# A change to a kernel

A Trainium2 kernel in Tile. Each change is traced through the code before it is run; then its result is given, and at the end why.

## The inputs

From the reference program:

~~~python
D_MODEL = 1024
BATCH = 1
SEQ = 1024
DEPTH = 2
GRID_W = 64
CTX_LEN = 256
HEAD_DIM = 64
SWA_HEADS = 6
SWA_KV_HEADS = 2
WINDOW = 128
GLB_HEADS = 6
GLB_KV_HEADS = 2
MLA_HEADS = 4
MLA_NOPE_DIM = 64
MLA_ROPE_DIM = 32
MLA_V_DIM = 64
MLA_Q_RANK = 256
MLA_KV_RANK = 128
MIX_WIDTH = (SWA_HEADS + GLB_HEADS) * HEAD_DIM + MLA_HEADS * MLA_V_DIM
BLOCK = 128
ROPE_THETA = 10000.0
N_EXPERTS = 16
N_GROUPS = 4
EXPERTS_PER_GROUP = N_EXPERTS // N_GROUPS
TOPK_GROUPS = 1
GROUP_SCORE_TOPK = 2
TOP_K = 2
D_EXPERT = 512
D_SHARED = 512
MOE_BLOCK = 128
EPS = 1e-6
NEG_INF = -1e30
IN_SPLIT_SIZES = (SWA_HEADS * HEAD_DIM, SWA_KV_HEADS * HEAD_DIM, SWA_KV_HEADS * HEAD_DIM,
                  GLB_HEADS * HEAD_DIM, GLB_KV_HEADS * HEAD_DIM, GLB_KV_HEADS * HEAD_DIM,
                  MLA_Q_RANK, MLA_KV_RANK, MLA_ROPE_DIM)
IN_WIDTH = sum(IN_SPLIT_SIZES)
IN_SPLIT_POINTS = tuple(int(p) for p in np.cumsum(IN_SPLIT_SIZES)[:-1])
_drawn_inputs = setup_inputs
def setup_inputs(seed: int = 0) -> dict:
    key = jax.random.key(seed)
    ks = jax.random.split(key, 26)
    L, D, E = DEPTH, D_MODEL, N_EXPERTS
    def nrm(k, shape, s):
        return jax.random.normal(k, shape, jnp.float32) * s
    return {
        "x": nrm(ks[0], (BATCH, SEQ, D), 1.0),
        "c": nrm(ks[1], (BATCH, D), 1.0),
        "ctx": nrm(ks[2], (BATCH, CTX_LEN, D), 1.0),
        "c_ctx": nrm(ks[3], (D,), 1.0),
        "w_mod": nrm(ks[4], (L, D, 6 * D), 0.5 * D ** -0.5),
        "b_mod": nrm(ks[5], (L, 6 * D), 0.02),
        "norm_mix_g": 1.0 + nrm(ks[6], (L, D), 0.1),
        "norm_ffn_g": 1.0 + nrm(ks[7], (L, D), 0.1),
        "w_in": nrm(ks[8], (L, D, IN_WIDTH), D ** -0.5),
        "w_out": nrm(ks[9], (L, MIX_WIDTH, D), MIX_WIDTH ** -0.5),
        "swa_sink": nrm(ks[10], (L, SWA_HEADS), 0.5),
        "glb_q_gain": 1.0 + nrm(ks[11], (L, HEAD_DIM), 0.1),
        "glb_k_gain": 1.0 + nrm(ks[12], (L, HEAD_DIM), 0.1),
        "mla_q_gain": 1.0 + nrm(ks[13], (L, MLA_Q_RANK), 0.1),
        "mla_w_uq": nrm(ks[14], (L, MLA_Q_RANK, MLA_HEADS * (MLA_NOPE_DIM + MLA_ROPE_DIM)), MLA_Q_RANK ** -0.5),
        "mla_kv_gain": 1.0 + nrm(ks[15], (L, MLA_KV_RANK), 0.1),
        "mla_w_ukv": nrm(ks[16], (L, MLA_KV_RANK, MLA_HEADS * (MLA_NOPE_DIM + MLA_V_DIM)), MLA_KV_RANK ** -0.5),
        "router_w": nrm(ks[17], (D, E), D ** -0.5),
        "router_bias": nrm(ks[18], (E,), 0.01),
        "exp_w_gate": nrm(ks[19], (L, E, D, D_EXPERT), D ** -0.5),
        "exp_w_up": nrm(ks[20], (L, E, D, D_EXPERT), D ** -0.5),
        "exp_w_down": nrm(ks[21], (L, E, D_EXPERT, D), D_EXPERT ** -0.5),
        "shr_w_gate": nrm(ks[22], (L, D, D_SHARED), D ** -0.5),
        "shr_w_up": nrm(ks[23], (L, D, D_SHARED), D ** -0.5),
        "shr_w_down": nrm(ks[24], (L, D_SHARED, D), D_SHARED ** -0.5),
        "final_norm_g": 1.0 + nrm(ks[25], (D,), 0.1),
    }
def setup_inputs(seed=0):
    import zlib
    import numpy as np
    out = dict(_drawn_inputs(seed))
    spreads = {}
    factors = {'swa_sink': 8.0, 'glb_q_gain': 5.028, 'glb_k_gain': 6.778, 'mla_q_gain': 4.125}
    for name, (base, spread) in spreads.items():
        noise = np.random.default_rng([zlib.crc32(name.encode()), seed]).standard_normal(out[name].shape)
        drawn = base * np.exp(spread * noise) if base else spread * noise
        out[name] = __import__('jax').numpy.asarray(drawn.astype(out[name].dtype))
    for name, factor in factors.items():
        out[name] = (out[name] * factor).astype(out[name].dtype)
    return out
~~~

## The kernel

This version passes the check below. Parts that the changes do not touch are left out, as marked.

~~~python
from contextlib import ExitStack
import numpy as np
import concourse.bass as bass
import concourse.tile as tile
from concourse import mybir
F32 = mybir.dt.float32
F32R = mybir.dt.float32r
BF16 = mybir.dt.bfloat16
I32 = mybir.dt.int32
AF = mybir.ActivationFunctionType
OP = mybir.AluOpType
AX = mybir.AxisListType
ET = mybir.EngineType
PSUM = bass.MemoryType.PSUM
DRAM = bass.MemoryType.DRAM
P = 128
D = 1024
KD = D // P
DEPTH = 2
NB = 10
NCB = 2
T = NB * P
CTX = NCB * P
E = 16
CAP = 256
OVF = 18
NSLOT = E * CAP + OVF * P
IN_W = 1696
GRP = ((0, 448), (448, 896), (896, 1280), (1280, 1696))
EPS = 1e-6
NEG = -1e30
MLA_SCALE = 96.0 ** -0.5
PBUF = 10
RING = 8
MW = 256
RAWS = 4
_CONST = (("ident", 128), ("rot", 1536), ("mask", 640),
# ... lines 38 to 42 left out
CW = _o
def host_consts():
# ... lines 45 to 58 left out
    c["iota"] = np.tile(np.arange(E), (128, 1))
    c["key16"] = np.tile(E - np.arange(E), (128, 1))
    c["key4"] = np.tile(4 - np.arange(4), (128, 1))
    c["lev"] = np.tile(128.0 * np.arange(8), (128, 1))
    c["blk"] = np.tile(np.arange(OVF), (128, 1))
# ... lines 64 to 79 left out
class Net:
    def __init__(self, tc, I, out, dbg=None):
        self.tc, self.nc, self.I, self.out, self.dbg = tc, tc.nc, I, out, dbg or {}
        self.es = ExitStack()
    def pool(self, es, name, bufs=1, space=None):
        kw = {} if space is None else {"space": space}
        if space is None or space == PSUM:
            kw["reuse_waits"] = "tile"
        return es.enter_context(self.tc.tile_pool(name=name, bufs=bufs, **kw))
    def t(self, pool, tag, shape, dt=F32, bufs=None):
        kw = {} if bufs is None else {"bufs": bufs}
        return pool.tile(list(shape), dt, name=tag, tag=tag, **kw)
    def split(self, hi, lo, src):
        self.nc.scalar.copy(hi, src)
        self.nc.vector.tensor_tensor(lo, src, hi.bitcast(F32), op=OP.subtract)
    def mm3(self, ps, ah, al, bh, bl, start, stop):
        mm = self.nc.tensor.matmul
        mm(ps, ah, bh, start=start, stop=False)
        mm(ps, ah, bl, start=False, stop=False)
        mm(ps, al, bh, start=False, stop=stop)
    def rinv(self, pool, ss, n, w=1, tag="ri"):
        nc = self.nc
        ms = self.t(pool, tag + "m", [P, w])
        nc.vector.tensor_scalar(ms[:], ss, 1.0 / n, EPS, op0=OP.mult, op1=OP.add)
        r = self.t(pool, tag, [P, w])
        nc.gpsimd.tensor_tensor(r[:], ms[:], self.mhalf[:, 0:1].to_broadcast([P, w]), op=OP.pow)
        return r
    def const(self, pool, first, last):
        a, b = COFF[first][0], COFF[last][1]
        t = self.t(pool, "c_" + first, [P, b - a])
        self.nc.sync.dma_start(t[:], self.I["consts"][:, a:b])
        for n, (x, y) in COFF.items():
            if a <= x and y <= b:
                self.c[n] = t[:, x - a:y - a]
        return t
    def setup(self):
        nc, I = self.nc, self.I
# ... lines 117 to 130 left out
        self.sel = self.t(cp, "selr", [P, 2], F32R)
        nc.scalar.copy(self.sel[:], c2[:, 128:130])
        self.trib = self.t(cp, "trib", [P, P], BF16)
        nc.scalar.copy(self.trib[:], c2[:, 0:128])
        self.oneb = self.t(cp, "oneb", [P, P], BF16)
        nc.vector.memset(self.oneb[:], 1.0)
        self.scT = self.t(cp, "scT", [P, KD, 32])
        nc.vector.memset(self.scT[:], 0.0)
        craw = self.t(tp, "craw", [P, 2, KD])
        nc.scalar.dma_start(craw[:, 0], I["c"].rearrange("o (k p) -> p (o k)", p=P))
        nc.scalar.dma_start(craw[:, 1], I["c_ctx"].rearrange("(k p) -> p k", p=P))
        nc.scalar.activation(self.scT[:, :, 0], craw[:, 0], AF.Silu)
        nc.scalar.activation(self.scT[:, :, 1], craw[:, 1], AF.Silu)
        self.rw = self.t(cp, "rw", [P, KD, 32], F32R)
        rraw = self.t(tp, "rraw", [P, KD, E])
# ... lines 146 to 148 left out
        self.rb = self.t(cp, "rb", [P, E])
        nc.scalar.dma_start(self.rb[:], I["router_bias"].partition_broadcast(P))
        self.mod = [[self.dr.tile([2, D], F32, name=f"mod{l}_{s}", tag=f"mod{l}_{s}") for s in range(6)]
                    for l in range(DEPTH)]
        d = lambda n, s, dt=F32: self.dr.tile(s, dt, name=n, tag=n)
# ... lines 154 to 156 left out
        for l in range(DEPTH):
            self.S.append(dict(
                q=d(f"q{l}", [2, 6, P, T]), k=d(f"k{l}", [2, 2, P, T]),
                v=d(f"v{l}", [8, P, NB, P]), mq=d(f"mq{l}", [2, 4, 96, T]), mk=d(f"mk{l}", [2, 4, 96, T]),
                x=[d(f"x{l}_{b}", [P, D], F32) for b in range(NB)],
                h2=self.h2, xs=[d(f"xs{l}_{b}", [P, D], F32) for b in range(NB)],
                ys=self.ys, tok=d(f"tok{l}", [NSLOT, 1], F32)))
    def mod_steps(self, pool, ps, l, c0, wtile, q):
        nc, I = self.nc, self.I
        W = MW
        st = {}
        def load():
            w = st["w"] = wtile()
            src = I["w_mod"][l, :, c0:c0 + W].rearrange("(k p) n -> p k n", p=P)
            nc.sync.dma_start(w[:, 0:4], src[:, 0:4])
            nc.sync.dma_start(w[:, 4:8], src[:, 4:8])
        def first():
            m = st["m"] = ps("m1")
            for k in range(KD):
                j = 32 * (k % 4)
                nc.tensor.matmul(m[j:j + 32, 0:W], self.scT[:, k, :], st["w"][:, k, :], start=(k < 4), stop=(k >= 4))
            hl = st["hl"] = self.t(pool, "mhl", [P, 2, W], F32R, bufs=1)
            self.split(hl[:, 0], hl[:, 1], m[:, 0:W])
        def second():
            m2, hl = ps("m2"), st["hl"]
            nc.tensor.matmul(m2[0:2, 0:W], self.sel[:], hl[:, 0], start=True, stop=False)
            nc.tensor.matmul(m2[0:2, 0:W], self.sel[:], hl[:, 1], start=False, stop=True)
            row = self.t(pool, "mrow", [2, 3, W], bufs=2)
            q.dma_start(row[:, 0], I["b_mod"][l, c0:c0 + W].partition_broadcast(2))
            seg, at = divmod(c0, D)
            if seg in (1, 4):
                g = I["norm_mix_g" if seg == 1 else "norm_ffn_g"][l, at:at + W]
                q.dma_start(row[:, 2], g.partition_broadcast(2))
            nc.vector.tensor_tensor(row[:, 1], m2[0:2, 0:W], row[:, 0], op=OP.add)
            if seg in (1, 4):
                nc.vector.scalar_tensor_tensor(row[:, 1], row[:, 1], 1.0, row[:, 2], op0=OP.add, op1=OP.mult)
            q.dma_start(self.mod[l][seg][:, at:at + W], row[:, 1])
        return load, first, second
    def first_mods(self, pool, hp, ps, st):
        nc, I = self.nc, self.I
        W, n = MW, D // MW
        A, B = st["A"], st["B"] = self.t(hp, "A", [P, D]), self.t(hp, "B", [P, D])
        selb = self.t(pool, "selb", [P, 2, P], F32R)
        nc.scalar.copy(selb[:], self.sel[:].bitcast(F32)[:, :, None].to_broadcast([P, 2, P]))
        todo = [(seg, i * W) for seg in (1, 0) for i in range(n)]
        ld = []
        def load():
            if len(ld) == len(todo):
                return
            seg, at = todo[len(ld)]
            c0 = seg * D + at
            w = self.t(pool, "wmod", [P, KD, W], bufs=3)
            src = I["w_mod"][0, :, c0:c0 + W].rearrange("(k p) n -> p k n", p=P)
            nc.sync.dma_start(w[:, 0:4], src[:, 0:4])
            nc.sync.dma_start(w[:, 4:8], src[:, 4:8])
            r = self.t(pool, "brow", [P, 2, W], bufs=3)
            nc.scalar.dma_start(r[:, 0], I["b_mod"][0, c0:c0 + W].partition_broadcast(P))
            if seg:
                nc.scalar.dma_start(r[:, 1], I["norm_mix_g"][0, at:at + W].partition_broadcast(P))
            ld.append((w, r))
        for i in range(3):
            load()
        for i, (seg, at) in enumerate(todo):
            w, r = ld[i]
            m = ps("m1")
            for k in range(KD):
                j = 32 * (k % 4)
                nc.tensor.matmul(m[j:j + 32, 0:W], self.scT[:, k, :], w[:, k, :], start=(k < 4), stop=(k >= 4))
            hl = self.t(hp, "mhl", [P, 2, W], F32R, bufs=1)
            self.split(hl[:, 0], hl[:, 1], m[:, 0:W])
            m2 = ps("m2")
            mt = self.t(pool, "mt", [P, W], bufs=2)
            for s, dst in ((1, (A if seg else B)[:, at:at + W]), (0, mt[:])):
                o = m2[:, s * W:(s + 1) * W]
                for z in range(2):
                    nc.tensor.matmul(o, selb[:, s], hl[:, z], start=(z == 0), stop=(z == 1))
                nc.vector.tensor_tensor(dst, o, r[:, 0], op=OP.add)
                if seg:
                    nc.vector.scalar_tensor_tensor(dst, dst, 1.0, r[:, 1], op0=OP.add, op1=OP.mult)
            load()
            nc.gpsimd.dma_start(self.mod[0][seg][0:1, at:at + W], mt[0:1, :])
    def mrow(self, pool, tag, l, seg, s, bufs=1):
        t = self.t(pool, tag, [P, D], bufs=bufs)
        self.nc.scalar.dma_start(t[:], self.mod[l][seg][s, :].partition_broadcast(P))
        return t
    def norm_r(self, pool, x, h):
        ss = self.t(pool, "ss", [P, 1], bufs=2)
        self.nc.scalar.activation(h[:], x, AF.Square, accum_out=ss[:])
        return self.rinv(pool, ss[:], D)
    def norm_mod(self, x, r, A, B, h):
        nc = self.nc
        nc.vector.scalar_tensor_tensor(h[:], x, r[:], A, op0=OP.mult, op1=OP.mult)
        nc.vector.tensor_tensor(h[:], h[:], B, op=OP.add)
    def transp8(self, hT, h, ps):
        nc = self.nc
        for g in range(2):
            tp = ps(self, "tp", [P, 4, P])
            for j in range(4):
                k = 4 * g + j
                nc.tensor.transpose(tp[:, j], h[:, k * P:(k + 1) * P], self.ident)
            self.split(hT[:, 0, 4 * g:4 * g + 4], hT[:, 1, 4 * g:4 * g + 4], tp[:])
    def gather(self, pool, l, b, bufs=1):
        nc, S = self.nc, self.S[l]
        x = self.t(pool, "x", [P, D], bufs=bufs)
        nc.sync.dma_start(x[:], S["xs"][b])
        y = []
        for j in range(2):
            y.append(self.t(pool, f"y{j}", [P, D], bufs=bufs))
            nc.gpsimd.indirect_dma_start(
                out=y[j][:], out_offset=None, in_=S["ys"][:, :],
                in_offset=bass.IndirectOffsetOnAxis(ap=self.slot[:, b, j:j + 1], axis=0))
        return x, *y
    def combine(self, l, b, x, y0, y1, gate, pool=False):
        nc = self.nc
        e = nc.gpsimd if pool else nc.vector
        nc.scalar.mul(y0[:], y0[:], self.wts[:, b, 0:1])
        nc.vector.scalar_tensor_tensor(y1[:], y1[:], self.wts[:, b, 1:2], y0[:], op0=OP.mult, op1=OP.add)
        e.tensor_tensor(y1[:], y1[:], gate[:], op=OP.mult)
    def rope(self, out, src, C, Sg, tmp, n, nf):
        nc = self.nc
        d = 4 * nf
        cb = C.rearrange("p (o d) -> p o d", o=1).to_broadcast([P, n, d])
        s5 = src.rearrange("p n (h a f) -> p n h a f", h=2, a=2)
        t5 = tmp.rearrange("p n (h a f) -> p n h a f", h=2, a=2)
        g5 = Sg.rearrange("p (o h a f) -> p o h a f", o=1, h=2, a=2)
        for a in range(2):
            nc.vector.tensor_tensor(t5[:, :, :, a], s5[:, :, :, 1 - a],
                                    g5[:, :, :, a].to_broadcast([P, n, 2, nf]), op=OP.mult)
        nc.vector.tensor_tensor(out, src, cb, op=OP.mult)
        nc.vector.tensor_tensor(out, out, tmp, op=OP.add)
    def qkv(self, l):
        es = ExitStack()
        with es:
            self.projections(l, es)
    def projections(self, l, es):
        nc, I, tc = self.nc, self.I, self.tc
        S = self.S[l]
        pp = self.pool(es, "qkvp", space=PSUM)
        PSB = {"tp": 2, "qkv": 4, "aux": 2}
# ... lines 296 to 298 left out
        hp = self.pool(es, "qkvh")
        psm = lambda tag: self.t(pp, {"m1": "tp", "m2": "aux"}[tag], [P, 512], bufs=2)
        st = {}
        if l == 0:
# ... lines 303 to 307 left out
        wh, wl = {}, {}
        for g, (a, b) in enumerate(GRP):
            for kh in range(2):
                w = b - a
# ... lines 312 to 318 left out
        raw = raw_()[:, 0:768].rearrange("p (k n) -> p k n", k=2)
# ... lines 320 to 322 left out
        raw = raw_()[:, 0:512]
        nc.sync.dma_start(raw, I["mla_w_ukv"][l])
        self.split(ukv[:, 0], ukv[:, 1], raw)
        gq = self.t(hp, "gq", [P, 2, 64])
        nc.scalar.dma_start(gq[:, 0], I["glb_q_gain"][l].partition_broadcast(P))
        nc.scalar.dma_start(gq[:, 1], I["glb_k_gain"][l].partition_broadcast(P))
        nc.vector.tensor_scalar(gq[:, 0], gq[:, 0], 0.125, None, op0=OP.mult)
        gm = self.t(hp, "gm", [P, 384])
        nc.scalar.dma_start(gm[:, 0:256], I["mla_q_gain"][l].partition_broadcast(P))
        nc.scalar.dma_start(gm[:, 256:384], I["mla_kv_gain"][l].partition_broadcast(P))
        def fetch(b):
            lat = b >= NCB
# ... lines 335 to 346 left out
        def fronts(b, f):
            x, A, B = f[0], f[-2], f[-1]
            d = {}
            def one():
                if l:
                    self.combine(l - 1, b, *f[:4], pool=b > 0)
            def two():
                if l:
                    nc.vector.tensor_tensor(x[:], x[:], f[2][:], op=OP.add)
                    if b >= NCB:
                        nc.sync.dma_start(S["x"][b], x[:])
                d["h"] = f[1] if l else self.t(hp, "h", [P, D], bufs=1)
                d["r"] = self.norm_r(hp, x[:], d["h"])
            def three():
                self.norm_mod(x[:], d["r"], A[:], B[:], d["h"])
            hT = [None, None]
            def trans(g):
                t = hT[g] = self.t(hp, f"hT{g}", [P, 2, 4, P], F32R, bufs=1)
                tp = ps(self, "tp", [P, 4, P])
                for j in range(4):
                    k = 4 * g + j
                    nc.tensor.transpose(tp[:, j], d["h"][:, k * P:(k + 1) * P], self.ident)
                self.split(t[:, 0], t[:, 1], tp[:])
            return hT, (one, two, three, lambda: trans(0), lambda: trans(1))
        def product(b, g, hT, half, pt=None):
            kv_only = l == DEPTH - 1 and b < NCB
            a = (384, 0, 128, 256)[g] if kv_only else 0
            c = (448, 192, 384, 416)[g] if kv_only else GRP[g][1] - GRP[g][0]
            if pt is None:
                pt = ps(self, "qkv", [P, 512])
            for j in range(4):
                i = half
                self.mm3(pt[:, a:c], hT[i][:, 0, j], hT[i][:, 1, j], wh[g, i][:, j, a:c], wl[g, i][:, j, a:c],
                         i + j == 0, i * j == 3)
            return pt
        mods = []
        if l == 0:
            wt = lambda: raw_().rearrange("p (k n) -> p k n", k=KD)
            n = 6 * D // MW
            mods = [self.mod_steps(hp, psm, i // n, i % n * MW, wt, nc.sync) for i in range(2 * D // MW, 2 * n)]
        nmods = len(mods)
        done = {"load": 0, "first": 0}
        def mod_slot():
            i = done["first"]
            if i > nmods or not nmods:
                return
            while done["load"] < min(i + 2, nmods):
                mods[done["load"]][0]()
                done["load"] += 1
            if i:
                mods[i - 1][2]()
            if i < nmods:
                mods[i][1]()
            done["first"] += 1
        with tc.manual_schedule(engines={ET.PE, ET.Activation, ET.DVE, ET.Pool}):
            hT, fr = fronts(0, fetch(0))
# ... lines 403 to 406 left out
            for b in range(NB + 1):
# ... lines 408 to 432 left out
                if b + 2 < NB:
                    nxt = fetch(b + 2)
            while nmods and done["first"] <= nmods:
                mod_slot()
    def block_qkv(self, hp, ps, l, b, uq, ukv, gq, gm):
# ... lines 438 to 440 left out
        j = b - NCB
        blk = slice(b * P, (b + 1) * P)
        Rr = self.t(hp, "Rr", [P, 16, 64], bufs=2)
        VS = self.t(hp, "VS", [P, 8, 2, 64], F32R, bufs=2)
# ... lines 445 to 451 left out
        if lat:
            rot = self.t(hp, "rot", [P, 192], bufs=2)
            at = COFF["rot"][0] + 192 * j
            nc.scalar.dma_start(rot[:], self.I["consts"][:, at:at + 192])
            c64, s64, c32, s32 = rot[:, 0:64], rot[:, 64:128], rot[:, 128:160], rot[:, 160:192]
        def evA(p):
            if not kv_only:
                nc.scalar.mul(Rr[:, 0:6], v3(p, 0, 6), 0.125)
            nc.scalar.copy(Rr[:, 6:7], v3(p, 384, 1))
        def evB(p):
            nc.scalar.copy(Rr[:, 7:8], v3(p, 0, 1))
            if not kv_only:
                nc.scalar.copy(Rr[:, 8:12], v3(p, 192, 4))
            self.split(VS[:, 0:2, 0], VS[:, 0:2, 1], v3(p, 64, 2))
        def evC(p):
            if not kv_only:
                nc.scalar.copy(Rr[:, 12:16], v3(p, 0, 4))
            else:
                nc.scalar.copy(Rr[:, 14:16], v3(p, 128, 2))
            self.split(VS[:, 2:4, 0], VS[:, 2:4, 1], v3(p, 256, 2))
        def evD(p):
# ... lines 473 to 476 left out
            if not kv_only:
                nc.scalar.activation(lt[:, 0:256], p[:, 0:256], AF.Square, scale=0.0625, accum_out=s2[:, 0:1])
            nc.scalar.copy(kr[:, 0:1], p[:, 384:416].rearrange("p (o d) -> p o d", o=1))
            z = k0 // 2
            r2 = self.rinv(hp, s2[:, z:2], 1, 2 - z, "r2")
# ... lines 482 to 486 left out
        def rope_swa():
            if lat:
                q0 = 6 if kv_only else 0
                self.rope(Rr[:, q0:8], Rr[:, q0:8], c64,
                          s64, tmp()[:, q0:8], 8 - q0, 16)
        def tables():
            gt = d["gt"] = self.t(hp, "gt", [P, 2, 2, 64], bufs=1)
            if lat:
                for qk in range(2):
                    gsw = gq[:, qk].rearrange("p (h a f) -> p h a f", h=2, a=2)
                    nc.gpsimd.tensor_tensor(gt[:, qk, 0], c64, gq[:, qk], op=OP.mult)
                    s4 = s64.rearrange("p (h a f) -> p h a f", h=2, a=2)
                    o4 = gt[:, qk, 1].rearrange("p (h a f) -> p h a f", h=2, a=2)
                    for a in range(2):
                        nc.gpsimd.tensor_tensor(o4[:, :, a], s4[:, :, a], gsw[:, :, 1 - a], op=OP.mult)
        def glb1():
            Rt = d["Rt"] = tmp()
            nc.scalar.activation(Rt[:, g0:16], Rr[:, g0:16], AF.Square)
            sg = self.t(hp, "sg", [P, 8], bufs=2)
            nc.vector.tensor_reduce(sg[:, 0:ng], Rt[:, g0:16], axis=AX.X, op=OP.add)
            d["rg"] = self.rinv(hp, sg[:, 0:ng], 64, ng, "rg")
        def glb2():
# ... lines 509 to 515 left out
            MK = d["MK"] = self.t(hp, "MK", [P, 4, 96], bufs=1)
# ... lines 517 to 527 left out
        def latT():
            lt = d["lt"]
            t = d["latT"] = self.t(hp, "sT", [P, 2, 4, P], F32R, bufs=2)
            tp = ps(self, "aux", [P, 4, P])
            for k in range(k0, 3):
                nc.tensor.transpose(tp[:, k], lt[:, k * P:(k + 1) * P], self.ident)
            self.split(t[:, 0, k0:3], t[:, 1, k0:3], tp[:, k0:3])
        def mla():
            latT = d["latT"]
            MK = d["MK"]
            MQ = d["MQ"] = self.t(hp, "MQ", [P, 4, 96], bufs=1)
# ... lines 539 to 546 left out
            if not kv_only:
# ... lines 548 to 553 left out
                else:
                    nc.scalar.mul(MQ[:], pq3, MLA_SCALE)
            nc.scalar.copy(MK[:, :, 0:64], pk3[:, :, 0:64])
            self.split(VS[:, 4:8, 0], VS[:, 4:8, 1], pk3[:, :, 64:128])
            nc.sync.dma_start(S["v"][:, :, b, :].rearrange("h p d -> p h d"),
                              VS[:].rearrange("p h s d -> p h (s d)").bitcast(F32))
        def spill(dst, n, r, srcs):
            HT = self.t(hp, "sT", [P, 2, 4, P], F32R, bufs=2)[0:r]
            tp = ps(self, "aux", [P, 4, P])
            for a, src in enumerate(srcs):
                nc.tensor.transpose(tp[0:r, a], src, self.ident)
            self.split(HT[:, 0, 0:n], HT[:, 1, 0:n], tp[0:r, 0:n])
            for z in range(2):
                nc.sync.dma_start(dst[z].rearrange("h p t -> p h t"), HT[:, z, 0:n].bitcast(F32))
        pair = lambda h: Rr[:, h:h + 2].rearrange("p n d -> p (n d)")
        def q(i):
            if not kv_only:
                spill(S["q"][:, 3 * i:3 * i + 3, :, blk], 3, P, [pair(8 * i + 2 * a) for a in range(3)])
        def k():
            spill(S["k"][:, :, :, blk], 2, P, [pair(6), pair(14)])
        def mq():
            if not kv_only:
                spill(S["mq"][:, :, :, blk], 4, 96, [d["MQ"][:, a] for a in range(4)])
        def mk():
            spill(S["mk"][:, :, :, blk], 4, 96, [d["MK"][:, a] for a in range(4)])
        return {"ev": (evA, evB, evC, evD), "rope": lambda: (rope_swa(), tables()),
                "late": ((glb1,), (latT, glb2), (mla,), (lambda: q(0),), (mk,), (lambda: q(1),), (mq,), (k,))}
    def attention(self, l, yT):
        nc, I = self.nc, self.I
        S = self.S[l]
        es = ExitStack()
        with es:
# ... lines 586 to 590 left out
            sk = self.t(ap, "sink", [P, 2, 6])
            nc.sync.dma_start(sk[:, 0], I["swa_sink"][l].partition_broadcast(P))
            nc.vector.tensor_scalar(sk[:, 1], sk[:, 0], -1.0, None, op0=OP.mult)
            self.const(ap, "mask", "mask")
            self.prods = []
            units = [(h, r) for h in range(16) for r in [(2, 6), (6, 10)]]
            loaded = {}
            def load(h):
                if h < 16 and h not in loaded:
                    loaded[h] = self.load_head(ap, l, h, loaded.get(h - 1))
            pend = []
            with self.tc.manual_schedule(engines={ET.PE, ET.Activation, ET.DVE, ET.Pool}):
                todo = []
                lag = []
                if l < DEPTH - 1:
                    L = self.load_ctx(ap, l, 0)
                    py = {}
                    for h in range(16):
# ... lines 609 to 611 left out
                        if h == 12:
                            load(0)
                        q, kt = self.ctx_head(ap, pp, yT, h, L, sk, py)
                        self.tick(q, pend, [todo.pop(0)] if h > 1 else [])
                        todo.append(kt)
                        if h in (5, 11):
                            L = nxt
                else:
                    load(0)
                for n in range(len(units) + 3):
                    qs = []
                    if n < len(units):
                        h, r = units[n]
                        load(h + 1)
                        Pd = {}
                        qs = [self.softmax(ap, pp, l, h, qb, loaded[h], Pd, sk) for qb in range(*r)]
                    parts = len(qs) or 1
                    done = 0
                    LAG = 3 if n < len(units) and units[n][0] < 6 else 2
                    for i in range(parts):
                        if i == min(LAG, parts - 1) and n >= 1:
                            left = todo[done:]
                            todo = left + lag
                            done = 0
                            lag = []
                        q = qs[i] if qs else None
                        k = len(todo) - done
                        m = -(-k // (parts + LAG - i)) if i >= LAG else -(-k // (LAG - i))
                        if not qs:
                            m = k
                        self.tick(q, pend, todo[done:done + m])
                        done += m
                    todo = todo[done:]
                    if n < len(units):
                        lag = self.pv(ap, pp, yT, h, r, loaded[h], Pd)
                    if l == 0 and n in (14, 16, 18, 20):
# ... lines 648 to 653 left out
    def tick(self, q, pend, kts):
# ... lines 655 to 673 left out
        if q:
            q["exp"]()
            pend.append(q["norm"])
    def load_head(self, ap, l, h, old):
        nc, S = self.nc, self.S[l]
        L = dict(old) if old else {}
        if h < 12:
            g = h // 6
            kv = (h % 6) // 3
            if h % 3 == 0:
                K = self.t(ap, "K", [P, 2, T], F32R, bufs=2)
                r = slice(64 * kv, 64 * kv + 64)
                nc.sync.dma_start(K[0:64, 0].bitcast(F32), S["k"][0, g, r])
                nc.sync.dma_start(K[64:128, 0].bitcast(F32), S["k"][0, g, r])
                nc.sync.dma_start(K[0:64, 1].bitcast(F32), S["k"][1, g, r])
                V = self.t(ap, "V", [P, NB, P], F32R, bufs=2)
                nc.sync.dma_start(V[:].bitcast(F32), S["v"][2 * g + kv])
                L["K"], L["V"] = K, V
            Q = self.t(ap, "Q", [P, 2, T], F32R, bufs=2)
            a = CTX if l == DEPTH - 1 else 0
            u = slice(64 * (h % 2), 64 * (h % 2) + 64)
            for z in range(2):
                nc.sync.dma_start(Q[64 * z:64 * z + 64, 0, a:].bitcast(F32), S["q"][z, h // 2, u, a:])
            L["Q"] = Q
        else:
            m = h - 12
            K = self.t(ap, "K", [P, 2, T], F32R, bufs=2)
            Q = self.t(ap, "Q", [P, 2, T], F32R, bufs=2)
# ... lines 702 to 705 left out
            V = self.t(ap, "V", [P, NB, P], F32R, bufs=2)
            nc.sync.dma_start(V[:].bitcast(F32), S["v"][4 + m])
            L = {"K": K, "Q": Q, "V": V}
        return L
    def load_ctx(self, ap, l, g):
# ... lines 711 to 713 left out
        K = flat(self.t(ap, "K", [P, 2, T], F32R, bufs=2))
        Q = flat(self.t(ap, "Q", [P, 2, T], F32R, bufs=2))
        V = flat(self.t(ap, "V", [P, NB, P], F32R, bufs=2))
        t = slice(0, CTX)
        if g < 2:
            nk = 2
            K = K[:, 0:4 * CTX].rearrange("p (v z t) -> p v z t", v=2, z=2)
            Q = Q[:, 0:6 * CTX].rearrange("p (h t) -> p h t", t=CTX)
# ... lines 722 to 728 left out
        else:
            nk = 4
            K = K[:, 0:8 * CTX].rearrange("p (v z t) -> p v z t", v=4, z=2)
            Q = Q[:, 0:8 * CTX].rearrange("p (v z t) -> p v z t", v=4, z=2)
# ... lines 733 to 735 left out
        V = V[:, 0:nk * CTX].rearrange("p (v b d) -> p v b d", v=nk, b=NCB)
        dma(V.bitcast(F32), S["v"][2 * g:2 * g + nk, :, 0:NCB].rearrange("v p b d -> p v b d"))
        return K, Q, V
    def ctx_head(self, ap, pp, yT, h, L, sk, py):
        nc = self.nc
        K, Q, V = L
# ... lines 742 to 744 left out
        def sl():
            mm = nc.tensor.matmul
            pl = self.t(pp, "sl", [P, 1024], bufs=2)
            d["l"] = pl[:, 0:2 * CTX].rearrange("p (b k) -> p b k", b=NCB)
            st = d["st"] = self.t(ap, "st", [P, 12], bufs=4)
            for b in range(NCB):
                dst, qs = d["l"][:, b], slice(b * P, b * P + P)
                if mla:
                    self.mm3(dst, Q[0:96, u, 0, qs], Q[0:96, u, 1, qs], K[0:96, u, 0], K[0:96, u, 1], True, True)
                else:
                    mm(dst, Q[:, h % 6, qs], K[:, u, 0], start=True, stop=False)
                    mm(dst, Q[0:64, h % 6, qs], K[0:64, u, 1], start=False, stop=True)
            nc.vector.tensor_reduce(st[:, 0:2], d["l"], axis=AX.X, op=OP.max, negate=True)
            if swa:
                nc.vector.tensor_tensor(st[:, 0:2], st[:, 0:2], sk[:, 1, h:h + 1].to_broadcast([P, 2]), op=OP.min)
        def exp():
            st = d["st"]
            p = d["p"] = self.t(ap, "P", [P, T], bufs=PBUF)[:, 0:2 * CTX].rearrange("p (b k) -> p b k", b=NCB)
            for b in range(NCB):
                nc.scalar.activation(p[:, b], d["l"][:, b], AF.Exp, bias=st[:, b:b + 1], scale=1.0,
                                     accum_out=st[:, 2 + b:3 + b])
            if swa:
                nc.scalar.activation(st[:, 4:6], st[:, 0:2], AF.Exp, bias=sk[:, 0, h:h + 1], scale=1.0)
        def norm():
            st, p = d["st"], d["p"]
            if swa:
                nc.vector.tensor_tensor(st[:, 2:4], st[:, 2:4], st[:, 4:6], op=OP.add)
            nc.vector.reciprocal(st[:, 6:8], st[:, 2:4])
            nc.gpsimd.tensor_tensor(p, p, st[:, 6:8, None].to_broadcast([P, NCB, CTX]), op=OP.mult)
        def trans():
            tp = d["tp"] = self.t(pp, "tp", [P, 4, P], bufs=2)
            for kb in range(NCB):
                for b in range(NCB):
                    nc.tensor.transpose(tp[:, NCB * kb + b], d["p"][:, b, kb * P:kb * P + P], self.ident)
        def split():
            pt = d["pt"] = self.t(ap, "pt", [P, 2, 4, P], F32R, bufs=4)
            self.split(pt[:, 0], pt[:, 1], d["tp"][:])
        def prod():
# ... lines 783 to 786 left out
            for kb in range(NCB):
                for i in range(2):
                    nc.tensor.matmul(o, V[:, u, kb], d["pt"][:, i, NCB * kb:NCB * kb + NCB],
                                     start=(kb + i == 0), stop=(kb + i == 2))
            if z:
                yt = self.t(ap, "yt", [64, 2, 512], bufs=2)
                nc.scalar.copy(yt[:, 0], py[0][0:64])
                nc.vector.tensor_copy(yt[:, 1], py[0][64:128])
                for a in range(2):
                    c = slice(a * CTX, (a + 1) * CTX)
                    nc.gpsimd.tensor_tensor(yT[64 * a:64 * a + 64, h // 2, 0:CTX], yt[:, 0, c], yt[:, 1, c], op=OP.add)
        def pv():
            self.prods.append(prod)
            if len(self.prods) > 2:
                self.prods.pop(0)()
        no = lambda: None
        return {"sl": sl, "sc": no, "mx": no, "exp": exp, "norm": norm}, dict(t=trans, split=split, pv=pv)
    def softmax(self, ap, pp, l, h, qb, L, Pd, sk):
        nc = self.nc
        K, Q = L["K"], L["Q"]
        qs = slice(qb * P, (qb + 1) * P)
        swa = h < 6
        mla = h >= 12
# ... lines 810 to 814 left out
        d = {}
        def score(dst, a, b):
            mm = nc.tensor.matmul
            if mla:
                self.mm3(dst, Q[0:96, 0, qs], Q[0:96, 1, qs], K[0:96, 0, a:b], K[0:96, 1, a:b], True, True)
            else:
                mm(dst, Q[:, 0, qs], K[:, 0, a:b], start=True, stop=False)
                mm(dst, Q[0:64, 0, qs], K[0:64, 1, a:b], start=False, stop=True)
        w = CTX + nl
        def swa_score():
# ... lines 825 to 838 left out
            init = sk[:, 1, h:h + 1]
            for i, (a, b, m) in enumerate(mk):
                nc.vector.tensor_tensor_reduce(sm[:, a:b], pl[:, a:b], mask[:, m:m + b - a], -1.0, init,
                                               OP.add, OP.min, st[:, i:i + 1])
                init = st[:, i:i + 1]
            d["nm"] = init
        def sl():
            if swa:
                return swa_score()
            st = d["st"] = self.t(ap, "st", [P, 12], bufs=4)
            pl = self.t(pp, "sl", [P, 1024], bufs=2)
            for a in range(k0, k1, 512):
                b = min(a + 512, k1)
                score(pl[:, a - k0:b - k0], a, b)
            nc.vector.tensor_reduce(st[:, 1:2], pl[:, 0:nl], axis=AX.X, op=OP.max)
            d["l"] = pl[:, 0:nl]
        def sc():
            if not swa:
                pc = d["c"] = self.t(pp, "sc", [P, 512], bufs=1)
                score(pc[:, 0:CTX], 0, CTX)
        def mx():
            if swa:
                return
            st, pc = d["st"], d["c"]
            nc.vector.tensor_reduce(st[:, 0:1], pc[:, 0:CTX], axis=AX.X, op=OP.max)
            nc.vector.tensor_reduce(st[:, 2:3], st[:, 0:2], axis=AX.X, op=OP.max, negate=True)
            d["nm"] = st[:, 2:3]
        def exp():
            st, nm = d["st"], d["nm"]
            p = d["p"] = self.t(ap, "P", [P, T], bufs=PBUF)
            Pd[qb] = (p, k0)
            if swa:
                nc.scalar.activation(p[:, 0:w + 1], d["l"][:, 0:w + 1], AF.Exp, bias=nm, scale=-1.0,
                                     accum_out=st[:, 4:5])
                return
            nc.scalar.activation(p[:, 0:CTX], d["c"][:, 0:CTX], AF.Exp, bias=nm, scale=1.0, accum_out=st[:, 4:5])
            nc.scalar.activation(p[:, CTX:w], d["l"], AF.Exp, bias=nm, scale=1.0, accum_out=st[:, 5:6])
        def norm():
            st, p = d["st"], d["p"]
            tot = st[:, 4:5]
            if not swa:
                tot = st[:, 10:11]
                nc.gpsimd.tensor_tensor(tot, st[:, 4:5], st[:, 5:6], op=OP.add)
            nc.vector.reciprocal(st[:, 11:12], tot)
            nc.gpsimd.tensor_tensor(p[:, 0:w], p[:, 0:w], st[:, 11:12].to_broadcast([P, w]), op=OP.mult)
        return {"sl": sl, "sc": sc, "mx": mx, "exp": exp, "norm": norm}
    def pv(self, ap, pp, yT, h, r, L, Pd):
        nc = self.nc
        V = L["V"]
# ... lines 888 to 890 left out
        tiles = [(kb, q0, q1) for kb in range(NCB)]
        for kb in range(NCB, NB):
# ... lines 893 to 896 left out
            if a < b:
                tiles.append((kb, a, b))
        st = {}
        def trans(i):
            kb, a, b = tiles[i]
            tp = st["tp", i] = self.t(pp, "tp", [P, 4, P], bufs=2)
            for qb in range(a, b):
                p, k0 = Pd[qb]
                c = kb * P if kb < NCB else CTX + kb * P - k0
                nc.tensor.transpose(tp[:, qb - a], p[:, c:c + P], self.ident)
        def split(i):
            kb, a, b = tiles[i]
            pt = st[i] = self.t(ap, "pt", [P, 2, 4, P], F32R, bufs=4)
            n = b - a
            self.split(pt[:, 0, 0:n], pt[:, 1, 0:n], st["tp", i][:, 0:n])
        def prod(i):
# ... lines 913 to 919 left out
            for z in range(2):
                nc.tensor.matmul(o, V[:, kb], pt[:, z, 0:n], start=(i == 0 and z == 0),
                                 stop=(i == len(tiles) - 1 and z == 1))
            if i == len(tiles) - 1:
                yt = self.t(ap, "yt", [64, 2, 512], bufs=2)
                w = nq * P
                for u in range(2):
                    nc.scalar.copy(yt[:, u, 0:w], py[64 * u:64 * u + 64, 0:w])
                z = 64 * (h % 2)
                nc.gpsimd.tensor_tensor(yT[z:z + 64, h // 2, q0 * P:q1 * P], yt[:, 0, 0:w], yt[:, 1, 0:w], op=OP.add)
        def pv(i):
            self.prods.append(lambda: prod(i))
            if len(self.prods) > 2:
                self.prods.pop(0)()
        return [dict(t=lambda i=i: trans(i), split=lambda i=i: split(i), pv=lambda i=i: pv(i))
                for i in range(len(tiles))]
    def wout(self, l, yT):
        nc, I = self.nc, self.I
        S = self.S[l]
        last = l == DEPTH - 1
        es = ExitStack()
        with es:
# ... lines 942 to 944 left out
            PSB = {"tp": 2, "o": 2, "lg": 2}
# ... lines 946 to 952 left out
            for b in range(NCB if last else 0, NB):
                lat = b >= NCB
                s = 0 if lat else 1
                if b in (0, NCB):
                    gate = self.mrow(wp, "gate", l, 2, s)
                    A = self.mrow(wp, "A", l, 4, s)
                    B = self.mrow(wp, "B", l, 3, s)
# ... lines 960 to 968 left out
                for n in range(2):
                    o = ps(self, "o", [P, 512])
                    c = slice(n * 512, (n + 1) * 512)
                    for k in range(KD):
                        self.mm3(o[:], yh[:, 0, k], yh[:, 1, k], w[k // 2][:, 0, k % 2, c], w[k // 2][:, 1, k % 2, c],
# ... lines 974 to 983 left out
                for k in range(KD):
                    nc.tensor.matmul(lg[:], hT[:, 0, k], self.rw[:, k], start=(k == 0), stop=False)
                    nc.tensor.matmul(lg[:, 0:E], hT[:, 1, k], self.rw[:, k, 0:E], start=False, stop=(k == KD - 1))
                t16 = self.t(rp, "t16", [P, 2, E], bufs=2)
# ... lines 988 to 992 left out
    def route(self, l, rt, ps):
        nc = self.nc
        S = self.S[l]
        V, G = nc.vector, nc.gpsimd
# ... lines 997 to 1016 left out
        def first_max(o, v, key, n):
            red(m[:], v, OP.max)
            tt(o, v, bc(m, n), op=OP.is_equal)
            tt(o, o, row(key, n), op=OP.mult)
            red(m[:], o, OP.max)
            tt(o, o, bc(m, n), op=OP.is_equal)
# ... lines 1023 to 1044 left out
        A = self.t(rt, "A", [P, nb, E], BF16)
# ... lines 1046 to 1119 left out
    def load_half(self, rp, w, kind, i, u, src):
        nc = self.nc
        raw = self.t(rp, "raw", [P, 2, 512], bufs=RAWS)
        if kind == "gu":
            s = src[u][i * 256:(i + 1) * 256, :]
        else:
            s = src[2][u * 256:(u + 1) * 256, i * 512:(i + 1) * 512]
        nc.sync.dma_start(raw[:], s.rearrange("(k p) n -> p k n", p=P))
        c = slice(u * 1024, u * 1024 + 1024)
        r = raw[:].rearrange("p k n -> p (k n)")
        self.split(w[:, 0, c], w[:, 1, c], r)
    def load_piece(self, wp, rp, kind, i, src):
        w = self.t(wp, "w", [P, 2, 2048], F32R, bufs=RING)
        for u in range(2):
            self.load_half(rp, w, kind, i, u, src)
        return w
    def gu_mm(self, g, hT, w, kps=range(4)):
        for kp in kps:
            for m in range(2):
                for k2 in range(2):
                    k = 2 * kp + k2
                    c = slice((2 * m + k2) * 512, (2 * m + k2 + 1) * 512)
                    self.mm3(g[m][:], hT[:, 0, k], hT[:, 1, k], w[kp][:, 0, c], w[kp][:, 1, c], k == 0, k == KD - 1)
    def d_mm(self, o, aT, w, ns=range(2)):
        for n in ns:
            for k in range(4):
                c = slice(k * 512, (k + 1) * 512)
                self.mm3(o[n][:], aT[:, 0, k], aT[:, 1, k], w[n][:, 0, c], w[n][:, 1, c], k == 0, k == 3)
    def act(self, hp, g):
        a = self.t(hp, "a", [P, 512], bufs=2)
        self.nc.scalar.activation(a[:], g[0][:], AF.Silu)
        self.nc.vector.tensor_tensor(a[:], g[1][:], a[:], op=OP.mult)
        return a
    def actT(self, hp, ps, a):
        tp = ps(self, "tp", [P, 4, P])
        for k in range(4):
            self.nc.tensor.transpose(tp[:, k], a[:, k * P:(k + 1) * P], self.ident)
        aT = self.t(hp, "aT", [P, 2, 4, P], F32R, bufs=2)
        self.split(aT[:, 0], aT[:, 1], tp[:])
        return aT
    def y_out(self, hp, o, dst):
        y = self.t(hp, "y", [P, D], bufs=2)
        self.nc.scalar.copy(y[:, 0:512], o[0][:])
        self.nc.vector.tensor_copy(y[:, 512:1024], o[1][:])
        self.nc.gpsimd.dma_start(dst, y[:])
    def moe(self, l):
        nc, I, tc = self.nc, self.I, self.tc
        S = self.S[l]
# ... lines 1168 to 1170 left out
        with es:
# ... lines 1172 to 1175 left out
            PSB = {"tp": 2, "g": 2, "u": 2, "o": 2}
# ... lines 1177 to 1179 left out
            def fetch(src=None, idx=None):
                hr = self.t(hp, "hr", [P, D], bufs=2)
                if idx is None:
                    nc.sync.dma_start(hr[:], src)
                else:
                    nc.gpsimd.indirect_dma_start(out=hr[:], out_offset=None, in_=S["h2"][:, :],
                                                 in_offset=bass.IndirectOffsetOnAxis(ap=idx, axis=0))
                return hr
            def hidden(hr):
                hT = self.t(hp, "hT", [P, 2, KD, P], F32R, bufs=2)
                def half(g):
                    tp = ps(self, "tp", [P, 4, P])
                    for j in range(4):
                        k = 4 * g + j
                        nc.tensor.transpose(tp[:, j], hr[:, k * P:(k + 1) * P], self.ident)
                    self.split(hT[:, 0, 4 * g:4 * g + 4], hT[:, 1, 4 * g:4 * g + 4], tp[:])
                return hT, half
            def both(hr):
                hT, half = hidden(hr)
                half(0)
                half(1)
                return hT
# ... lines 1202 to 1209 left out
            W = {}
            todo = [(*x, u) for x in order for u in range(2)]
            free = [2 * RING]
            def piece(n=1):
                for _ in range(n):
                    if todo and free[0]:
                        kind, e, i, u = todo.pop(0)
                        free[0] -= 1
                        if u == 0:
                            W[kind, e, i] = self.t(wp, "w", [P, 2, 2048], F32R, bufs=RING)
                        self.load_half(rp, W[kind, e, i], kind, i, u, shr if e < 0 else srcs[e])
# ... lines 1221 to 1225 left out
            def gates(b):
                if b in (b0, NCB):
                    g = self.t(rt, "gate", [P, D])
                    nc.sync.dma_start(g[:], self.mod[l][5][0 if b >= NCB else 1, :].partition_broadcast(P))
                    gate[0] = g
            def sh_out(b, o, n):
                c = slice(n * 512, n * 512 + 512)
                if n == 0:
                    gate["x"] = self.t(hp, "y", [P, D], bufs=2)
                    nc.sync.dma_start(gate["x"][:], S["x"][b])
                    gates(b)
                x = gate["x"]
                z = self.t(rt, "z5", [P, 512], bufs=1)
                nc.vector.tensor_tensor(z[:], o[n][:], gate[0][:, c], op=OP.mult)
                nc.gpsimd.tensor_tensor(x[:, c], x[:, c], z[:], op=OP.add)
                if n == 1:
                    nc.gpsimd.dma_start(S["xs"][b], x[:])
# ... lines 1243 to 1292 left out
    def routed(self, l, hp, ps, two, outp, fetch, hidden, both, hr, piece, free, todo, gus, ds_):
        nc, tc = self.nc, self.tc
        S = self.S[l]
        def skip(o, lhs, rhs):
            for t in o:
                nc.tensor.matmul(t[:], lhs, rhs, start=True, stop=True)
# ... lines 1299 to 1371 left out
    def overflow(self, l, hp, ps, wp, rp, i, fetch, both, two, outp):
        nc, I = self.nc, self.I
        S = self.S[l]
# ... lines 1375 to 1392 left out
        nc, I = self.nc, self.I
# ... lines 1394 to 1439 left out
_INS = ["x", "c", "ctx", "c_ctx", "w_mod", "b_mod", "norm_mix_g", "norm_ffn_g", "w_in", "w_out", "swa_sink",
        "glb_q_gain", "glb_k_gain", "mla_q_gain", "mla_w_uq", "mla_kv_gain", "mla_w_ukv", "router_w", "router_bias",
        "exp_w_gate", "exp_w_up", "exp_w_down", "shr_w_gate", "shr_w_up", "shr_w_down", "final_norm_g"]
def kernel(**inputs):
# ... lines 1444 to 1446 left out
    arrays, I = {}, {}
    for name in _INS + ["consts"]:
        a = host_consts() if name == "consts" else np.ascontiguousarray(inputs[name])
        arrays[f"in_{name}_dram"] = a
        I[name] = nc.dram_tensor(f"in_{name}_dram", a.shape, mybir.dt.from_np(a.dtype), kind="ExternalInput").ap()
    out = nc.dram_tensor("out_0_dram", (1, 1024, D), F32, kind="ExternalOutput").ap()
# ... lines 1453 to 1457 left out
~~~

## The check

Each version is built for the chip and then run in the instruction-level simulator with its race detector on. The run must end, and the outputs must be finite and agree with the reference within bounds. A version can fail by a data race, a semaphore race, a deadlock, NaN or inf, wrong values, a read of memory that it has not written, or a refusal by the build. The simulator fills memory that was never written with NaN and refuses most reads of bytes that still belong to an earlier tile. Tile gives a tile its slot at its first write; tiles of one tag take their slots in the order in which the code first writes them, while other ready work may be reordered; a deadlock over slots is found when the kernel is built.

## Change 1, to the kernel above

~~~diff
--- before.py
+++ after.py
@@ -199,6 +199,11 @@
         selb = self.t(pool, "selb", [P, 2, P], F32R)
         nc.scalar.copy(selb[:], self.sel[:].bitcast(F32)[:, :, None].to_broadcast([P, 2, P]))
         todo = [(seg, i * W) for seg in (1, 0) for i in range(n)]
+        brow = self.t(pool, "brow", [34, D])
+        nc.scalar.dma_start(brow[0:2], I["b_mod"][0, D:2 * D].partition_broadcast(2))
+        nc.scalar.dma_start(brow[32:34], I["b_mod"][0, 0:D].partition_broadcast(2))
+        grow = self.t(pool, "grow", [P, D])
+        nc.scalar.dma_start(grow[:], I["norm_mix_g"][0].partition_broadcast(P))
         ld = []
         def load():
             if len(ld) == len(todo):
@@ -209,31 +214,36 @@
             src = I["w_mod"][0, :, c0:c0 + W].rearrange("(k p) n -> p k n", p=P)
             nc.sync.dma_start(w[:, 0:4], src[:, 0:4])
             nc.sync.dma_start(w[:, 4:8], src[:, 4:8])
-            r = self.t(pool, "brow", [P, 2, W], bufs=3)
-            nc.scalar.dma_start(r[:, 0], I["b_mod"][0, c0:c0 + W].partition_broadcast(P))
-            if seg:
-                nc.scalar.dma_start(r[:, 1], I["norm_mix_g"][0, at:at + W].partition_broadcast(P))
-            ld.append((w, r))
-        for i in range(3):
-            load()
-        for i, (seg, at) in enumerate(todo):
-            w, r = ld[i]
+            ld.append(w)
+        def first(i):
             m = ps("m1")
             for k in range(KD):
                 j = 32 * (k % 4)
-                nc.tensor.matmul(m[j:j + 32, 0:W], self.scT[:, k, :], w[:, k, :], start=(k < 4), stop=(k >= 4))
+                nc.tensor.matmul(m[j:j + 32, 0:W], self.scT[:, k, :], ld[i][:, k, :], start=(k < 4), stop=(k >= 4))
+            load()
+            return m
+        for i in range(3):
+            load()
+        m = first(0)
+        for i, (seg, at) in enumerate(todo):
+            r = slice(0, 2) if seg else slice(32, 34)
+            nc.vector.tensor_tensor(m[r, 0:W], m[r, 0:W], brow[r, at:at + W], op=OP.add)
             hl = self.t(hp, "mhl", [P, 2, W], F32R, bufs=1)
             self.split(hl[:, 0], hl[:, 1], m[:, 0:W])
+            if i + 1 < len(todo):
+                m = first(i + 1)
             m2 = ps("m2")
+            for s in range(2):
+                for z in range(2):
+                    nc.tensor.matmul(m2[:, s * W:(s + 1) * W], selb[:, s], hl[:, z], start=(z == 0), stop=(z == 1))
             mt = self.t(pool, "mt", [P, W], bufs=2)
             for s, dst in ((1, (A if seg else B)[:, at:at + W]), (0, mt[:])):
                 o = m2[:, s * W:(s + 1) * W]
-                for z in range(2):
-                    nc.tensor.matmul(o, selb[:, s], hl[:, z], start=(z == 0), stop=(z == 1))
-                nc.vector.tensor_tensor(dst, o, r[:, 0], op=OP.add)
                 if seg:
-                    nc.vector.scalar_tensor_tensor(dst, dst, 1.0, r[:, 1], op0=OP.add, op1=OP.mult)
-            load()
+                    nc.vector.scalar_tensor_tensor(dst, o, 1.0, grow[:, at:at + W], op0=OP.add,
+                                                   op1=OP.mult)
+                else:
+                    nc.scalar.copy(dst, o)
             nc.gpsimd.dma_start(self.mod[0][seg][0:1, at:at + W], mt[0:1, :])
     def mrow(self, pool, tag, l, seg, s, bufs=1):
         t = self.t(pool, tag, [P, D], bufs=bufs)
~~~

### Trace

**Step 1. Hunks in order.**
- Hunk 1: new tile `brow` [34, D] in `pool`, with partitions 0:2 and 32:34 filled by two scalar-queue DMAs. New tile `grow` [P, D] is filled by one broadcast DMA.
- Hunk 2, `load()`: the per-piece `r` tile (tag "brow", [P, 2, W], bufs=3) goes, and `ld` now holds only `w` (tag "wmod", bufs=3).
- Hunk 2, `first(i)`: takes `m` from `ps("m1")` (tag "tp", if `ps` is `psm`), runs eight matmuls, then calls `load()`. `first(i + 1)` is issued before the `m2` matmuls of piece i.
- Hunk 2, bias: a VectorE add in place on `m[r, 0:W]` with `brow[r, at:at+W]`.
- Hunk 2, `m2`: four matmuls for s=0, then s=1, before any read of it. Evacuation is `scalar_tensor_tensor` with `grow` for seg 1 and `scalar.copy` for seg 0.

**Step 2. Loop counts.** W=256 and n=4, so `todo` has 8 entries: seg 1 at 0, 256, 512, 768, then seg 0 at the same offsets. Three loads come first, so `ld` has entries 0 to 2. `first(0)` reads `ld[0]` and then loads entry 3. In trip i=0, `first(1)` reads `ld[1]` and loads entry 4. In trip i=3, `first(4)` reads `ld[4]` (loaded by `first(1)`) and loads entry 7. In trip i=6, `first(7)` reads `ld[7]`, and `load()` returns because `len(ld) == len(todo)`. In trip i=7, `if i + 1 < len(todo)` is false. Every index exists at its use.

**Step 3. Slots of "wmod".** Entry 3 takes the slot of entry 0. Its DMA is traced after the eight matmuls of `first(0)`, the only readers of `w` 0. The release does not depend on anything later, so no cycle forms.

**Step 4. Can the reordered PE stream lock with "tp", "mhl" or "aux"?** "tp" has two slots: m0 in slot 0, m1 in slot 1, m2nd in slot 0 again. `first(2)` is issued in trip 1, after the add and split of m1. It needs m0 released, whose last readers are the split of trip 0. That split needs only the matmuls of `first(0)` and the free `mhl` slot. `mhl` has one slot: the split of trip 1 waits for the four `selb` matmuls of trip 0, which precede `first(2)` in PE order. PE order is first(0), first(1), m2(0), first(2), m2(1), and so on. m2(0) waits for split(0), which waits for nothing behind m2(0). "aux" has two slots, and the third `m2` waits for the evacuation of the first, which depends only on matmuls already issued. The chain always points backwards, even if PE keeps strict program order.

**Step 5. Does the Python name `m` get replaced too early?** `m = first(i + 1)` rebinds it after `self.split(hl[:, 0], hl[:, 1], m[:, 0:W])`. The rest of the trip uses `m2`, `mt` and `hl`, and not `m`. The next trip adds bias to its own `m`.

**Step 6. Bias arithmetic.** Matmul k writes rows j..j+31 with j = 32·(k%4). `scT[:, k, 0]` is c and `scT[:, k, 1]` is c_ctx, so each quadrant's rows 0 and 1 hold a partial sum for two of the eight k. The contraction with `sel` must sum all four quadrants with weight one, or the earlier result would already be wrong; its constant's lines are left out. Adding the bias to one quadrant's two rows adds it exactly once. Seg 1 uses rows 0:2, filled from `b_mod[0, D:2 * D]`, and c0 = D + at matches. Seg 0 uses rows 32:34, filled from `b_mod[0, 0:D]`. Both rows of each pair are broadcast, so c and c_ctx both receive it. The values match the removed `o + r[:, 0]`.

**Step 7. Is the add legal?** Output and first input are fp32 PSUM at start partition 0 or 32, and the other input is SBUF at the same start. The Trainium skill's PSUM page permits 4-byte VectorE writes and at most one PSUM tensor input; both hold. Only one SBUF tensor input exists, so the two-quadrant hang rule does not apply. In-place access is element for element in fp32 from PSUM, outside the two-port modes.

**Step 8. Is the add ordered against PE and ACT?** It touches the bank the matmuls wrote and that `scalar.copy` in `split` reads next. The write is a traced access to tile `m`, so Tile orders matmul, add, ACT read and DVE subtract by semaphores. `first(i + 1)` writes another slot, hence another bank. VectorE does not change the written-bits, and no later matmul accumulates onto this `m`: the next `m` in the slot starts with `start=(k < 4)` in each quadrant.

**Step 9. Unwritten rows of `brow`.** Rows 2..31 stay NaN. Reads are `brow[r, at:at + W]` with r only 0:2 or 32:34, columns up to 1024, all covered by the DMAs. `grow` is filled on 128 partitions and 1024 columns. Every row of `m` in 0:W is written by the four quadrants before the split reads 128 partitions.

**Step 10. Two groups in the `m2` bank.** 2W is 512 fp32, exactly 2048 bytes. The s=0 group runs start then stop. The s=1 start then clears the bank's bits but, per the Trainium skill's PSUM page, not its data. s=0 is already complete and never accumulates again. The second s=1 matmul finds its own columns' bits set and adds. `ctx_head` reads two such consecutive groups from one bank in the same way.

**Step 11. Evacuation.** Seg 1 computes (o + 1)·g with `o` in PSUM and `grow[:, at:at + W]` in SBUF: one PSUM input, shapes [128, 256], gain offset `at` as before. Seg 0 copies on ScalarE, which may read PSUM. `dst` for s=1 goes to A or B, and s=0 goes to `mt`. All of `mt` is written before `nc.gpsimd.dma_start` reads row 0. ACT and DVE share no concurrent access to one bank, since all reads of one `m2` come from the same engine in a trip.

**Step 12. Removed waits and space.** The removed `brow` ring took 3 × 2048 = 6144 bytes. The new tiles take 4096 + 4096 = 8192, a growth of 2048 bytes per partition. The pool's total cannot be formed because the lines of `projections` are left out. No other user of `r` remains, and the new DMAs are producers waited on by the add and by the gain product. No other printed tag "grow" appears.

**Step 13. Weighing.** No step leads to a fault. The riskiest new access is the in-place PSUM add on `m[32:34, 0:W]`. It is closed by the second `brow` DMA, which fills exactly those rows, and by the dependency on tile `m` before `self.split`. What remains is the small growth in an unseen pool. The forecast is that the version passes.

Verdict before the run: it passes the check (chance of passing: 88 in 100).

### Result

The version passed the check.

## Why change 1 passed

A near version deadlocked:

~~~text
DeadlockException: Deadlock detected!
Tile grow_220 (needed by I-221, InstDMACopy from kernel.py::217) is waiting for a slot of tag 'grow' (without tag= or offset=, a tile's tag is its name) of pool 'modw0' (bufs=3); all of that tag's slots are held by grow_190, grow_197, grow_204.
Tile wmod_262 (needed by I-263, InstDMACopy from kernel.py::210) is waiting for a slot of tag 'wmod' (without tag= or offset=, a tile's tag is its name) of pool 'modw0' (bufs=3); all of that tag's slots are held by wmod_199, wmod_215, wmod_235.
[cut]
~~~

From that version to this one (the hunks that bear on the fault; one other is left out):

~~~diff
--- before.py
+++ after.py
@@ -200,4 +200,9 @@
         nc.scalar.copy(selb[:], self.sel[:].bitcast(F32)[:, :, None].to_broadcast([P, 2, P]))
         todo = [(seg, i * W) for seg in (1, 0) for i in range(n)]
+        brow = self.t(pool, "brow", [34, D])
+        nc.scalar.dma_start(brow[0:2], I["b_mod"][0, D:2 * D].partition_broadcast(2))
+        nc.scalar.dma_start(brow[32:34], I["b_mod"][0, 0:D].partition_broadcast(2))
+        grow = self.t(pool, "grow", [P, D])
+        nc.scalar.dma_start(grow[:], I["norm_mix_g"][0].partition_broadcast(P))
         ld = []
         def load():
@@ -210,17 +215,10 @@
             nc.sync.dma_start(w[:, 0:4], src[:, 0:4])
             nc.sync.dma_start(w[:, 4:8], src[:, 4:8])
-            r = self.t(pool, "brow", [2, W], bufs=3)
-            nc.scalar.dma_start(r[:], I["b_mod"][0, c0:c0 + W].partition_broadcast(2))
-            g = None
-            if seg:
-                g = self.t(pool, "grow", [P, W], bufs=3)
-                nc.scalar.dma_start(g[:], I["norm_mix_g"][0, at:at + W].partition_broadcast(P))
-            ld.append((w, r, g))
+            ld.append(w)
         def first(i):
-            w, r, g = ld[i]
             m = ps("m1")
             for k in range(KD):
                 j = 32 * (k % 4)
-                nc.tensor.matmul(m[j:j + 32, 0:W], self.scT[:, k, :], w[:, k, :], start=(k < 4), stop=(k >= 4))
+                nc.tensor.matmul(m[j:j + 32, 0:W], self.scT[:, k, :], ld[i][:, k, :], start=(k < 4), stop=(k >= 4))
             load()
             return m
@@ -243,5 +241,6 @@
                 o = m2[:, s * W:(s + 1) * W]
                 if seg:
-                    nc.vector.scalar_tensor_tensor(dst, o, 1.0, g[:], op0=OP.add, op1=OP.mult)
+                    nc.vector.scalar_tensor_tensor(dst, o, 1.0, grow[:, at:at + W], op0=OP.add,
+                                                   op1=OP.mult)
                 else:
                     nc.scalar.copy(dst, o)
~~~

The easiest place to break was the early `load()`. It now sits inside `first(i)`, ahead of piece i's bias add, split and gain product. When `load()` asks for a rotating slot and all of that tag's slots are held, one of the holders must be released by work that does not wait behind that request.

The passing version allocates only `wmod` there. Entry 3 needs entry 0's slot, which the `first(0)` matmuls just issued release. The gain is one tile, `grow = self.t(pool, "grow", [P, D])`, filled before the loop and never reallocated.

The near version took `g = self.t(pool, "grow", [P, W], bufs=3)` in `load()`. Three loads fill the three slots. `first(0)` then asks for a fourth, `grow_220`, while the first is read only by trip 0's later `scalar_tensor_tensor`. The message reports this wait, with the slots held by grow_190, grow_197 and grow_204; that the first is freed only by trip 0's product is read from the code.

Likely closing link: the `grow` DMA is on `nc.scalar`, and so is the copy in `split` that follows. That copy feeds `hl`, then the `m2` matmuls, then the gain product that would free the slot. `wmod_262` fits as a consequence, since `first(2)` stands behind those `m2` matmuls on TensorE. The message is cut and does not print this link. The slot rule comes from the message and from the stated build rule.

On a chip. No chip run of this version is shown, and a pass in the simulator leaves that open.

The trace in hindsight. The forecast was right. Steps 3 and 4 decided it: the `wmod` slot needs only matmuls already issued, and the PE, "tp", "mhl" and "aux" chain points backwards. Step 4 has two false clauses. The first is "needs only the matmuls of `first(0)` and the free `mhl` slot": the split also needs the bias add on `m`, and so the `brow` DMA. The second is that the evacuation of the first `m2` "depends only on matmuls already issued": in seg 1 it also reads `grow`, and so needs the `grow` DMA. Both DMAs precede the loop, so the conclusion stands. Step 4 also left out the scalar queue, where the near version probably locked. Step 12 counted the removed ring's bytes rightly but not the slot waits that vanished with it. The result settles the space doubt, 2048 bytes of growth in a pool whose lines are left out, and the bias weight through `sel`. The slot counts rested on `ps` being `psm`, from left-out lines.

To carry over. When a prefetch moves ahead of its piece's consumers, check for every tag it allocates that the slot's last reader does not stand behind that allocation, or that the tile is allocated once outside the loop.
